# A change to a kernel

A Trainium2 kernel in raw Bass. Each change is traced through the code before it is run; then its result is given, and at the end why.

## The inputs

From the reference program:

~~~python
D_MODEL = 1024
BATCH = 1
SEQ = 256
DEPTH = 1
DEC_BATCH = 8
DEC_SEQ = 1
PAST_LEN = 256
PAGE_SIZE = 128
H_A = 4
DK_A = 128
DV_A = 128
W_A = H_A * DV_A
HGRN_CHUNK = 64
H_B = 4
DK_B = 64
DV_B = 2 * DK_B
QK_B = H_B * 2 * DK_B
W_B = H_B * DV_B
Q_BLOCK = 128
NEG_INF = -1e30
N_EXPERTS = 32
TOP_K = 4
D_FF = D_MODEL
SWIGLU_LIMIT = 7.0
SWIGLU_ALPHA = 1.702
MOE_BLOCK = 128
EPS = 1e-6
IN_SPLITS = (W_A, 2 * W_A, 3 * W_A, 4 * W_A, 4 * W_A + QK_B, 4 * W_A + 2 * QK_B,
             4 * W_A + 2 * QK_B + W_B, 4 * W_A + 2 * QK_B + W_B + D_MODEL)
D_IN = 4 * W_A + 2 * QK_B + W_B + 2 * D_MODEL
kernel_name = 'hgrn2_diffattn_moe_decoder_step'
~~~

The reference program's inputs, by name, type and shape:

~~~text
x_prompt: float32 [1, 256, 1024]
x_sample: float32 [8, 1, 1024]
cache_k: float32 [1, 20, 128, 4, 128]
cache_v: float32 [1, 20, 128, 4, 128]
state_hgrn: float32 [1, 8, 4, 128, 128]
page_table: int32 [8, 2]
c_prompt: float32 [1, 1024]
c_sample: float32 [8, 1024]
w_mod: float32 [1, 1024, 6144]
b_mod: float32 [1, 6144]
g_pre_mix: float32 [1, 1024]
g_post_mix: float32 [1, 1024]
g_pre_ffn: float32 [1, 1024]
g_post_ffn: float32 [1, 1024]
w_in: float32 [1, 1024, 5632]
hgrn_lb: float32 [2, 512]
g_hgrn: float32 [1, 4, 128]
lam_q1: float32 [1, 64]
lam_k1: float32 [1, 64]
lam_q2: float32 [1, 64]
lam_k2: float32 [1, 64]
g_subln: float32 [1, 128]
w_proj_a: float32 [1, 512, 1024]
w_proj_b: float32 [1, 512, 1024]
w_out: float32 [1, 1024, 1024]
w_router: float32 [1, 1024, 32]
b_router: float32 [1, 32]
w_gate_up: float32 [1, 32, 1024, 2048]
b_gate_up: float32 [1, 32, 2048]
w_down: float32 [1, 32, 1024, 1024]
b_down: float32 [1, 32, 1024]
~~~

## The kernel

This version passes the check below. Parts that the changes do not touch are left out, as marked.

~~~python
# ... lines 1 to 3 stand in the diff
import concourse.bass as bass
from concourse import mybir
F32 = mybir.dt.float32
BF16 = mybir.dt.bfloat16
I32 = mybir.dt.int32
U32 = mybir.dt.uint32
ALU = mybir.AluOpType
ACT = mybir.ActivationFunctionType
AX = mybir.AxisListType.X
P = 128
D = 1024
KC = D // P
TP = 256
NS = 8
T = TP + NS
NCH = 3
# ... lines 20 to 27 left out
E = 32
TOPK = 4
M = 32
MAXB = E + T * TOPK // M + 1
LIMIT = 7.0
ALPHA = 1.702
SIG_MAX = 1.0 / (1.0 + math.exp(-ALPHA * LIMIT))
EPS = 1e-6
LAM_INIT = 0.2
# ... lines 37 to 46 stand in the diff
                ("sbias", PAST + 1), ("pair", 32), ("selt", NS), ("maps", 2), ("lamc", 2), ("valid", 2)]
CONST = {}
_at = 0
for _n, _w in CONST_WIDTHS:
    CONST[_n] = (_at, _w)
    _at += _w
NCONST = _at
def constants():
    c = np.zeros((P, NCONST), np.float32)
    def put(name, a):
        at, w = CONST[name]
        c[: a.shape[0], at:at + w] = a
    p = np.arange(P)
    put("ident", np.eye(P))
    put("ones", np.ones((P, P)))
# ... lines 62 to 92 left out
UNITS = [("sc", i) for i in range(4)]
_mods = [("mod", g, k) for g in (1, 2) for k in range(KC)]
MODS_AFTER = 4 * [0] + 4 * [1] + 6 * [2] + 8 * [0]
for _i, _u in enumerate(IN_ORDER):
    for _half in range(2):
        UNITS.append(("in", _u, _half))
        _n = MODS_AFTER[2 * _i + _half]
# ... lines 100 to 103 left out
AUX_ORDER = ["vt"] + [f"xt{k}" for k in range(KC)] + """
# ... lines 105 to 108 left out
AUX_ORDER += "lp sm0 lc sm1 xs rt2 xa0 xa1 l0 rt0 xb0 xb1 l1 rt1".split()
CHUNKS = [2, 0, 1]
AUX = {n: i for i, n in enumerate(AUX_ORDER)}
PROJ_ORDER = [n for u in IN_ORDER for n in IN_NAMES[u]]
PROJ = {n: i for i, n in enumerate(PROJ_ORDER)}
NPROJ = len(PROJ_ORDER)
def build(nc, a, o):
    ctx = ExitStack()
    with ctx:
        def sb(name, shape, dt=F32):
            return ctx.enter_context(nc.sbuf_tensor(name, shape, dt))
        sems = {}
        def S(name):
# ... lines 122 to 128 stand in the diff
        at = 12 * SLOT
        for n, w in (("x", NCH * D), ("gates", 2 * KC * T), ("agT", H * T), ("va", 2 * W), ("vb", 2 * W), ("vas", W),
                     ("vbs", W), ("lamv", 256), ("cT", KC * 32), ("vrows", P), ("VTs", 72), ("VT", P)):
            low[n] = big[:, at:at + w]
            at += w
        assert at <= 9 * UNIT, at
        x = low["x"].rearrange("p (c d) -> p c d", c=NCH)
# ... lines 136 to 141 left out
        lamv = low["lamv"].rearrange("p (i n) -> p i n", i=4)
        cT = low["cT"].rearrange("p (k r) -> p k r", k=KC)
# ... lines 144 to 153 stand in the diff
        tok = sb("tok", [P, W])
        biases = sb("biases", [96, 2 * D], BF16)
        sel = sb("sel", [96, E], BF16)
        zeros = sb("zeros", [96, P], BF16)
        small = sb("small", [P, 672])
        A1 = sb("A1", [P, KC, 9])
        SH1 = sb("SH1", [P, KC, 9])
        A2 = sb("A2", [P, KC, 9])
        SH2 = sb("SH2", [P, KC, 9])
        tab = sb("tab", [1, E + 2], I32)
        used_tab = sb("used_tab", [1, E], I32)
        pgt = sb("pgt", [1, NS * NPG], I32)
# ... lines 166 to 169 left out
        def C(name, rows=P):
            at, w = CONST[name]
# ... lines 172 to 182 left out
        at = base + 4096 + H * T
        KT_ = late[:, at:at + H * T].rearrange("p (h t) -> p h t", h=H)
        ET_rows = late_tile(6, 2 * W).rearrange("p (c n) -> p c n", c=2)
        pa_tile = [late[:, base + 4096:base + 4096 + SLOT].rearrange("p (h n) -> p h n", h=H),
# ... lines 187 to 216 left out
        sh_pieces = late[:, 0:4 * SLOT].rearrange("p (i k n) -> p i k n", i=4, k=2)
# ... lines 218 to 222 left out
        wr = sb("wr", [P, KC, E])
# ... lines 224 to 238 left out
        at = 0
        for n, w in (("ssq", 3), ("rs", 3), ("lb", 12), ("omlb", 4), ("lam", 8), ("egl", 16), ("nm", 16),
                     ("l", 16), ("r", 16), ("snm", 1), ("sl", 1), ("sr", 1), ("top", 24), ("idx", 24),
                     ("idf", 24), ("ge", 12), ("gs", 3), ("gr", 3), ("g", 12), ("grel", 12),
                     ("nb", 32), ("incl", 32), ("cmp", 32), ("first", NCH), ("y2", 6), ("vaT", 32), ("vbT", 32),
                     ("osa", 32), ("osb", 32), ("gsl", 1), ("coef", 1), ("s2", 6), ("rs2", 3), ("lcon", 2 * E)):
            sm[n] = (at, w)
            at += w
        assert at <= 672, at
        def sv(n, lo=0, hi=None, rows=P, r0=0):
            s, w = sm[n]
            return small[r0:rows, s + lo:s + (w if hi is None else hi)]
        mo = {}
# ... lines 252 to 266 stand in the diff
        mask = cst[:, dead + 896:dead + 992].rearrange("p (c e) -> p c e", c=NCH)
        lg = cst[:, dead + 992:dead + 1088].rearrange("p (c e) -> p c e", c=NCH)
        picked = cst[:, dead + 1088:dead + 1472].rearrange("p (c k e) -> p c k e", c=NCH, k=TOPK)
        place = mo["Pm"].rearrange("p (c e) -> p c e", c=NCH)
        mo["eqG"] = cst[:, dead + 1088:dead + 1472]
        mo["Pg"] = cst[:, dead + 512:dead + 608]
        x1_last = modf[:, 0:D]
        squares = cst[:, dead:dead + 512]
        ffn_scale = [(0, 768, attf), (768, D, C("sbias")[:, 0:256])]
# ... lines 276 to 282 stand in the diff
            return tile[32 * j + 32 - NS:32 * j + 32, :].rearrange("t (u w) -> t u w", u=4)
        def own_cols_of(rows, j):
            return rows.rearrange("t (u g w) -> t g u w", u=4, g=4)[:, j]
        def x1_of(c):
            return x1_last if c == 1 else G[:, 1, :]
# ... lines 288 to 305 stand in the diff
            return PB[5 + (AUX[name] + 1) % 3]
        rows_of = [P, P, NS]
        def after_unit(n):
            u = UNITS[n]
            if u[0] == "mod":
# ... lines 311 to 313 left out
            if u[0] == "in" and u[1] == FIRST:
                return "aux_full", AUX["r4"] + 1
# ... lines 316 to 324 left out
        @block.sync
# ... lines 326 to 343 stand in the diff
                             (vrows[VC + 8:VC + 72, :], a["c_sample"].rearrange("a (k p) -> (a k) p", p=P)),
                             (cst[:, 0:P + E], a["consts"][:, 0:P + E])):
                sp.dma_start(dst, src).then_inc(S("small_loaded"), 16)
            sp.dma_start(x[:, 0:2, :], a["x_prompt"][0].rearrange("(c p) d -> p c d", p=P)).then_inc(S("x_loaded"), 16)
            for n, u in enumerate(UNITS):
                if n >= 4:
                    sem, value = after_unit(n - 4)
                    sp.wait_ge(S(sem), value)
# ... lines 352 to 354 left out
                if u[0] == "mod":
                    src = wmod[:, u[2], u[1] * 2048:(u[1] + 1) * 2048]
                elif u[0] == "sc":
                    src = wmod[:, 2 * u[1]:2 * u[1] + 2, D:2 * D]
                    dst = dst.rearrange("p (k n) -> p k n", k=2)
                elif u[0] == "in":
                    src = win[:, :, u[1] * 512 + u[2] * 256:u[1] * 512 + (u[2] + 1) * 256]
                    dst = dst.rearrange("p (k n) -> p k n", k=KC)
                elif u[0] == "pb":
# ... lines 364 to 368 left out
                    dst = dst.rearrange("p (k n) -> p k n", k=2)
# ... lines 370 to 376 stand in the diff
                    load_unit(0)
                    sp.wait_ge(S("out_stored"), 32)
                    sp.wait_ge(S("oa_gated"), 1)
                    load_unit(8)
            sp.wait_ge(S("merge_full"), 2 * KC)
            sp.wait_ge(S("st_stored"), 16)
            for h in range(2):
                sp.wait_ge(S(f"s0_{h}_stored"), 32)
            for n in range(1, 4):
                load_unit(n)
            sp.wait_ge(S("merge_free"), 2 * KC)
            load_unit(7)
            load_unit(6)
            sp.wait_ge(S("wo_half_used"), 1)
            load_unit(4)
            sp.wait_ge(S("yo_full"), 5)
            load_unit(5)
            sp.wait_ge(S("x_spilled"), 16 * 5)
            sp.wait_ge(S("h2_ready"), 2)
# ... lines 396 to 416 stand in the diff
                cols = slice(j * 256, (j + 1) * 256)
                sp.dma_start(x1r[32 * j:32 * j + NS, 2, 0:256], x_spill[TP:T, cols]).then_inc(S("x1_back"), 16)
                sp.dma_start(g2r[32 * j:32 * j + NS, 1, 0:256], g_rows[1, 1:9, cols]).then_inc(S("g2_loaded"), 16)
            for j in range(2):
                sp.wait_ge(S("final_ready"), 3)
                sp.dma_start(o[1][:, 0, j * 256:(j + 1) * 256], outr[32 * j:32 * j + NS, 2, 0:256]
                             ).then_inc(S("samples_stored"), 16)
            sp.wait_ge(S("samples_stored"), 64)
        @block.gpsimd
        def _(pool):
            pool.dma_start(pgt[0:1, :], a["page_table"].rearrange("(a b) n -> a (b n)", a=1)).then_inc(S("pg_loaded"), 16)
            pool.dma_start(mod[0:4, 0, :].rearrange("j (s n) -> j s n", s=2),
# ... lines 429 to 435 stand in the diff
                pool.dma_start(mod[32 * j:32 * j + 9, 1:3, :], src).then_inc(S("bmod_loaded"), 16)
            for i, n in enumerate(("lam_q1", "lam_k1", "lam_q2", "lam_k2")):
                pool.dma_start(lamv[:, i, :], bass.AP(a[n].tensor, 0, [[0, P], [1, 64]])).then_inc(S("lam_loaded"), 16)
            pool.dma_start(bias_f[:, 0:2 * D], a["b_gate_up"][0]).then_inc(S("bias_loaded"), 16)
            for j in range(4):
                g = a["g_post_mix"] if j < 2 else a["g_post_ffn"]
                src = bass.AP(g.tensor, (j % 2) * 512, [[0, 32], [1, 512]])
                pool.dma_start(gpost[32 * j:32 * j + 32, :], src).then_inc(S("gpost_loaded"), 16)
            for j in range(2):
                src = bass.AP(a["g_pre_ffn"].tensor, j * 512, [[0, 32], [1, 512]])
                pool.dma_start(gpre[32 * j:32 * j + 32, :], src).then_inc(S("gpost_loaded"), 16)
            pool.dma_start(wr[:, :, :], a["w_router"][0].rearrange("(k p) e -> p k e", p=P)).then_inc(S("wr_loaded"), 16)
# ... lines 448 to 451 left out
            def pages(b, dst, cache, sem):
                for g in range(NPG):
                    page = pool.value_load(pgt[0:1, b * NPG + g:b * NPG + g + 1], min_val=0,
                                           max_val=a["cache_k"].shape[1] - 1)
# ... lines 456 to 488 left out
            for which, (g, first) in enumerate(((1, 0), (2, 2), (1, 2), (2, 0))):
                for i in range(2):
                    j = first + i
                    pool.dma_start(g_rows[which, :, i * 512:(i + 1) * 512],
                                   mod[32 * j:32 * j + 9, g, :]).then_inc(S("rows_stored"), 16)
# ... lines 494 to 499 left out
            pool.memset(wide[:, 2 * D:3 * D], 0.0).then_inc(S("zeroed"), 1)
# ... lines 501 to 517 left out
            for j in range(4):
                pool.dma_start(own_cols_of(x_spill[TP:T, :], j), own_rows(sx1, j)).then_inc(S("x_spilled"), 16)
            pool.wait_ge(S("x1_half"), 2)
            pool.dma_start(x_spill[0:P, :], x1_of(0)).then_inc(S("x_spilled"), 16)
            pool.wait_ge(S("x1_half"), 4)
            pool.dma_start(x_spill[P:TP, :], x1_last).then_inc(S("last_spilled"), 16)
# ... lines 524 to 531 stand in the diff
                                   ).then_inc(S("bdown_loaded"), 16)
        @block.tensor
        def _(pe):
            def begin(name):
                if AUX[name] >= 3:
                    pe.wait_ge(S("aux_free"), AUX[name] - 2)
                return aux(name)
            def full(mm):
                mm.then_inc(S("aux_full"), 1)
            def unit(*key):
                n = UNIT_AT[key]
                pe.wait_ge(S(f"piece{n % 4}_landed"), 16 * (n // 4 + 1))
# ... lines 544 to 553 left out
            def first_bias(bank, kind):
                pe.wait_ge(S("bmod_loaded"), 16)
                for j in range(4):
                    pe.matmul(bank[32 * j:32 * j + 32, 0:256], ident[0:4, j:j + 1].to_broadcast([4, 32]),
                              mod[0:4, 0, kind * 256:(kind + 1) * 256], start=True, stop=False,
# ... lines 559 to 562 left out
            def first_mods(bank, i, kind):
                if i == 0 and kind == 0:
                    first_bias(bank, kind)
# ... lines 566 to 572 stand in the diff
                        mm = pe.matmul(bank[32 * j:32 * j + 32, 0:256], cT[:, 2 * i + k, :], w[:, k, j * 256:(j + 1) * 256],
                                       start=False, stop=(i == 3 and k == 1))
# ... lines 575 to 581 left out
            def first_cols(name, kind):
                pe.wait_ge(S("mod_free" if kind == 0 else "sc_rows"), 1)
                bank = begin(name)
                for q in range(2):
                    mm = tr(bank[:, q * P:(q + 1) * P], mod[:, 0, kind * 256 + q * P:kind * 256 + (q + 1) * P])
# ... lines 587 to 739 left out
            def outer(pair, b):
                banks = [begin(f"ou{2 * pair + i}{b}") for i in range(2)]
                pe.wait_ge(S("aux_free"), AUX["kks"] + 1)
# ... lines 743 to 767 left out
            def out_b(h):
                bank = begin(f"ob{h}")
                pe.wait_ge(S("aux_free"), AUX[f"pt{h}"] + 1)
# ... lines 771 to 819 left out
            def logit_const_parts():
                bank = begin("lp")
                pe.wait_ge(S("wr_loaded"), 32)
                pe.wait_ge(S("aux_free"), AUX["mt1"] + 1)
# ... lines 824 to 868 left out
            def branch(name, src, first):
                for s in range(KC):
                    if first + s == 2:
                        head_sums("a", ETf)
# ... lines 873 to 879 stand in the diff
                        pe.wait_ge(S("merge_free"), i - 3)
# ... lines 881 to 888 left out
            branch("pa", OA, KC)
# ... lines 890 to 912 left out
            def samples_T():
                bank = begin("xs")
                pe.wait_ge(S("h2_ready"), 1)
# ... lines 916 to 918 left out
            def sample_logits():
# ... lines 920 to 922 left out
                for q in range(2):
                    for j in range(4):
                        at = (4 * q + j) * E
# ... lines 926 to 975 left out
            cols = [GU[:, c * E:(c + 1) * E] for c in range(NCH)]
# ... lines 977 to 982 left out
                pe.matmul(cols[c], C("ones", 32), mask[0:32, 2, :], start=True, stop=False, tile_position=(0, 0))
# ... lines 984 to 991 left out
            pe.matmul(sums, C("ones", 32), mask[0:32, 2, :], start=True, stop=False, tile_position=(0, 0))
# ... lines 993 to 995 left out
            pe.matmul(cols[1], C("tri"), mask[:, 1, :], start=False, stop=True).then_inc(S("counts_full"), 1)
            pe.matmul(sums, C("ones"), mask[:, 1, :], start=False, stop=True).then_inc(S("counts_full"), 1)
            def down_biases():
                pe.wait_ge(S("bdown_loaded"), 16 * 8)
                pe.wait_ge(S("gate_T_ready"), 1)
                for c in range(2):
                    for half in range(2):
                        for j in range(4):
                            rows = slice(32 * j, 32 * j + 32)
                            pe.matmul(acc(c, half)[rows, :], gate_T[rows, c * E:(c + 1) * E], b_down[half][rows, :],
                                      start=False, stop=False, tile_position=(32 * j, 32 * j))
                for j in range(4):
                    rows = slice(32 * j, 32 * j + 32)
# ... lines 1009 to 1011 left out
            def groups(row):
                return row.rearrange("p (t u h j c) -> p t j h u c", t=2, u=2, h=2, j=2)
            def gather():
# ... lines 1015 to 1019 left out
                for j in range(4):
                    rows = slice(32 * j, 32 * j + 32)
# ... lines 1022 to 1025 left out
            def scatter_prompt(last, chunks=(0, 1)):
                for c in chunks:
                    for half in range(2):
                        rows = slice(64 * half + 32 * c, 64 * half + 32 * c + 32)
# ... lines 1030 to 1032 left out
            def scatter_samples(last):
                for j in range(4):
                    rows = slice(32 * j, 32 * j + 32)
                    mm = pe.matmul(ACC2[32 * j:32 * j + NS, 0:256], mo["PgT"][rows, TP:T],
                                   mo["y"][rows, (j % 2) * 256:(j % 2 + 1) * 256], start=False, stop=last,
                                   tile_position=(32 * j, 32 * j))
                mm.then_inc(S("scattered"), 1)
            def gates_T():
                for c in range(2):
                    for j in range(4):
                        pe.matmul(GU[32 * j:32 * j + 32, c * P:(c + 1) * P], mo["Pg"][:, c * M:(c + 1) * M],
                                  ident, start=True, stop=True, tile_position=(0, 32 * j))
                for j in range(4):
                    mm = pe.matmul(GU[32 * j:32 * j + 32, TP:T], mo["Pg"][0:32, 2 * M:3 * M], C("selt", 32),
                                   start=True, stop=True, tile_position=(0, 32 * j))
                mm.then_inc(S("gates_turned"), 1)
            def gate_up(e, b):
                    pe.wait_ge(S("xT_ready"), b + 1)
                    pe.wait_ge(S("pgT_ready"), b + 1)
# ... lines 1052 to 1065 stand in the diff
                    pe.wait_ge(S("y_ready"), b + 1)
                    gather()
                    scatter_prompt(False)
                    scatter_samples(False)
                    pe.wait_ge(S("pg_ready"), b + 1)
                    pe.wait_ge(S("gu_free"), b + 1)
# ... lines 1072 to 1092 stand in the diff
            pe.wait_ge(S("h2_ready"), NCH)
            gather()
            pe.wait_ge(S("aux_free"), AUX["rt1"] + 1)
# ... lines 1096 to 1119 left out
            for j in range(4):
                rows = slice(64 * (j // 2), 64 * (j // 2) + 64)
# ... lines 1122 to 1125 left out
            for c in range(2):
                for half in range(2):
                    rows = slice(64 * half, 64 * half + 64)
# ... lines 1129 to 1136 left out
        def _(act):
# ... lines 1138 to 1162 left out
            for k in range(KC):
                act.wait_ge(S("aux_full"), AUX[f"xt{k}"] + 1)
                act.wait_ge(S("aux_free"), AUX[f"xt{k}"])
# ... lines 1166 to 1175 left out
            def prompt_exp(h, m):
                i = 2 * h + m
                act.wait_ge(S("s_ready"), i + 1)
                for q, (lo, hi) in enumerate(((0, P), (P, 3 * P))):
# ... lines 1180 to 1182 left out
            def take_rows(name, dst):
                for c in range(2):
                    do(act.activation(dst[:, c, :], bank(f"{name}{c}")[:, :], ACT.Copy), "proj_free")
                if name == "va":
                    act.wait_ge(S("aux_full"), AUX["vbT"] + 1)
                do(act.activation(tok[:, :], bank(f"{name}s")[:, :], ACT.Copy), "proj_free")
# ... lines 1189 to 1195 stand in the diff
            act.wait_ge(S("lam_dots"), 1)
            do(act.activation(sv("lam", 2, 4), sv("lam", 0, 2), ACT.Exp), "lam_exp")
# ... lines 1198 to 1235 left out
            act.wait_ge(S("aux_free"), AUX["ob3"] + 1)
# ... lines 1237 to 1249 left out
            act.wait_ge(S("aux_free"), AUX["na0"])
            for i in range(3):
                act.wait_ge(S("aux_full"), AUX[f"na{i}"] + 1)
# ... lines 1253 to 1260 left out
            def x1_square(c, i):
                act.wait_ge(S("x1_half"), 2 * c + i + 1)
                cols = slice(i * 512, (i + 1) * 512)
                do(act.activation(squares[:, :], x1_of(c)[:, cols], ACT.Square,
                                  accum_out=sv("s2", 2 * c + i, 2 * c + i + 1)), "squares_ready")
            def sum_root(name, c, at):
                act.wait_ge(S("squares_summed"), at)
                do(act.activation(sv(name, c, c + 1), sv(name, c, c + 1), ACT.Sqrt, scale=1.0 / D,
                                  bias=eps[:, :]), "roots_ready")
            def group_root(name, bank):
                act.wait_ge(S("aux_full"), AUX[bank] + 1)
                act.wait_ge(S("aux_free"), AUX[bank])
                do(act.activation(sv(name, 2, 3), aux(bank)[:, 0:1], ACT.Sqrt, scale=1.0 / D, bias=eps[:, :]), "samples_act")
                act.nop().then_inc(S("aux_free"), 1)
            def x1T_copy(c, i, name):
                act.wait_ge(S("aux_full"), AUX[name] + 1)
                act.wait_ge(S("aux_free"), AUX[name])
# ... lines 1278 to 1280 left out
            def parts_copy(c):
                act.wait_ge(S("aux_full"), AUX[f"l{c}"] + 1)
                act.wait_ge(S("aux_free"), AUX[f"l{c}"])
# ... lines 1284 to 1287 left out
            act.wait_ge(S("aux_full"), AUX["lp"] + 1)
            act.wait_ge(S("aux_free"), AUX["lp"])
# ... lines 1290 to 1297 left out
            act.wait_ge(S("aux_full"), AUX["xs"] + 1)
# ... lines 1299 to 1316 left out
            x1T_copy(1, 1, "xb1")
            parts_copy(1)
            act.wait_ge(S("P_ready"), 1)
            do(act.activation(places.rearrange("p c e -> p (c e)"), GU[:, 0:NCH * E], ACT.Copy), "samples_act")
            for step, c in enumerate(CHUNKS):
# ... lines 1322 to 1336 stand in the diff
            act.wait_ge(S("scattered"), nblocks + 1)
            do(act.activation(out_sq[:, 0:256], ACC2[:, 0:256], ACT.Square, accum_out=sv("y2", 4, 5)), "m2_ready")
            for c in range(2):
                act.wait_ge(S("scattered"), nblocks + 2 + c)
                for half in range(2):
                    if half:
                        act.wait_ge(S("gain_read"), 2 * c + 2)
                    do(act.activation(out_sq, acc(c, half), ACT.Square,
                                      accum_out=sv("y2", 2 * c + half, 2 * c + half + 1)), "m2_ready")
            def root(c):
                act.wait_ge(S("m2_summed"), c + 1)
                do(act.activation(sv("rs", c, c + 1), sv("ssq", c, c + 1), ACT.Sqrt, scale=1.0 / D,
# ... lines 1349 to 1367 left out
        def _(dve):
# ... lines 1369 to 1373 left out
            def bank(name):
                dve.wait_ge(S("aux_full"), AUX[name] + 1)
                return aux(name)
            def ts(out, in_, s1, s2, op0, op1=None, sem="dve_link"):
                do(dve.tensor_scalar(out, in_, s1, s2, op0, op1) if op1 is not None
                   else dve.tensor_scalar(out, in_, s1, None, op0), sem)
# ... lines 1380 to 1441 left out
            dve.wait_ge(S("aux_free"), AUX["mt0"])
            free()
            tt(hT[:, :, TP:T], hT[:, :, TP:T], A1[:, :, 1:9], ALU.mult)
            for k in range(KC):
                ts(hT[:, k, 0:TP], hT[:, k, 0:TP], A1[:, k, 0:1], None, ALU.mult, sem="hT_ready")
# ... lines 1447 to 1461 left out
            for k in range(KC):
                ts(hT[:, k, 0:TP], hT[:, k, 0:TP], SH1[:, k, 0:1], None, ALU.add, sem="hT_ready")
# ... lines 1464 to 1478 left out
            for i in range(2):
                cols = slice(i * D, (i + 1) * D)
# ... lines 1481 to 1497 left out
            def biased(h, m):
                i = 2 * h + m
                b = bank(f"sc{h}{m}")
                at, _w = CONST["bias"]
# ... lines 1502 to 1507 left out
            def difference(h):
# ... lines 1509 to 1512 left out
                for q, (lo, hi) in enumerate(((0, P), (P, 3 * P))):
                    r0, r1 = sv("r", 4 * h + q, 4 * h + q + 1), sv("r", 4 * h + 2 + q, 4 * h + 3 + q)
# ... lines 1515 to 1640 left out
            def head_sum(branch, msf):
                for i in range(3):
                    cols = slice(i * 352, (i + 1) * 352)
# ... lines 1644 to 1710 left out
            def y_gain(c, i):
                dve.wait_ge(S("squares_ready"), 4 * c + i + 1)
                dve.wait_ge(S("g1_loaded"), 48)
                cols = slice(i * 512, (i + 1) * 512)
# ... lines 1715 to 1719 left out
            def residual(c):
                dve.wait_ge(S("roots_ready"), 2 * c + 1)
                do(dve.reciprocal(sv("rs", c, c + 1), sv("rs", c, c + 1)))
                for i in range(2):
                    cols = slice(i * 512, (i + 1) * 512)
# ... lines 1725 to 1737 left out
            def h2_rows(c):
                for lo, hi, row in ffn_shift:
                    stt(xn[:, c, lo:hi], xn[:, c, lo:hi], sv("rs2", c, c + 1), row, ALU.mult, ALU.add)
                dve.nop().then_inc(S("h2_ready"), 1)
            def read_logits(c):
                stt(lg[:, c, :], bank(f"rt{c}")[:, 0:E], sv("rs2", c, c + 1), sv("lcon", 0, E), ALU.mult, ALU.add)
                dve.wait_ge(S("aux_free"), AUX[f"rt{c}"])
# ... lines 1745 to 1756 left out
            def top_less(c):
                ts(sv("gr", c, c + 1), sv("top", 8 * c, 8 * c + 1), -1.0, None, ALU.mult, sem="top_ready")
# ... lines 1759 to 1767 left out
            dve.wait_ge(S("aux_free"), AUX["lc"])
# ... lines 1769 to 1808 left out
            pos = GU[:, 0:NCH * E].rearrange("p (c e) -> p c e", c=NCH)
# ... lines 1810 to 1812 left out
            do(dve.scalar_tensor_tensor(P3, C("iota_slot").unsqueeze(1).to_broadcast([P, NCH, M]), 1.0,
                                        sv("first").unsqueeze(2).to_broadcast([P, NCH, M]), ALU.add, ALU.is_equal), "P_ready")
            over = mo["eq"][:, 0:9 * E].rearrange("p (e s) -> p e s", e=E)
            dve.wait_ge(S("counts_full"), 2)
            tt(over, DN[:, 0:E].unsqueeze(2).to_broadcast([P, E, 9]),
               C("steps").unsqueeze(1).to_broadcast([P, E, 9]), ALU.is_gt)
            do(dve.tensor_reduce(sv("nb"), over, AX, ALU.add))
            do(dve.tensor_tensor_scan(sv("incl"), C("ones")[:, 0:E], sv("nb"), 0.0, ALU.mult, ALU.add))
            do(dve.memset(tab[0:1, :], 0))
            dve.wait_ge(S("gathered"), 1)
# ... lines 1823 to 1829 stand in the diff
            do(dve.memset(mo["y"], 0.0), "y_ready")
            dve.nop().then_inc(S("gates_turned"), 1)
            tt(sv("cmp"), sv("incl"), sv("nb"), ALU.subtract)
            dve.wait_ge(S("samples_act"), 7)
            stt(place, sv("cmp").unsqueeze(1).to_broadcast([P, NCH, E]), float(M), places, ALU.mult, ALU.add)
            tt(picked, onehot, place.unsqueeze(2).to_broadcast([P, NCH, TOPK, E]), ALU.mult)
            do(dve.tensor_reduce(sv("grel"), picked.rearrange("p c k e -> p (c k) e"), AX, ALU.add))
            ts(sv("grel", 2 * TOPK, 3 * TOPK), sv("grel", 2 * TOPK, 3 * TOPK), C("valid")[:, 1:2], None, ALU.add)
            do(dve.tensor_tensor(eq3, iota, g3, ALU.is_equal))
            for step, c in enumerate(CHUNKS):
                dve.wait_ge(S("ge_ready"), step + 1)
                do(dve.reciprocal(sv("gs", c, c + 1), sv("gs", c, c + 1)))
                ts(sv("ge", 4 * c, 4 * c + 4), sv("ge", 4 * c, 4 * c + 4), sv("gs", c, c + 1), None, ALU.mult)
                pick = picked[:, c, :, :]
                tt(pick, onehot[:, c, :, :], sv("ge", 4 * c, 4 * c + 4).unsqueeze(2).to_broadcast([P, TOPK, E]), ALU.mult)
# ... lines 1845 to 1851 stand in the diff
                dve.tensor_tensor(eqG3, eq3, ge3, ALU.mult).then_inc(S("eqG_ready"), 1)
                dve.tensor_scalar(sv("grel"), sv("grel"), float(-M), None, ALU.add).then_inc(S("grel_moved"), 1)
# ... lines 1854 to 1857 left out
                dve.wait_ge(S("gathered"), b + 1)
# ... lines 1859 to 1880 stand in the diff
                expert_block(b)
                dve.wait_ge(S("y_copied"), b + 1)
                for j in range(4):
                    rows, other = slice(32 * j, 32 * j + 32), slice(32 * (j ^ 1), 32 * (j ^ 1) + 32)
                    mm = dve.tensor_tensor(mo["y"][rows, :], DN[rows, :], mo["y_part"][other, :], ALU.add)
# ... lines 1886 to 1889 left out
            def gained(c, half):
                cols = slice(half * 512, (half + 1) * 512)
                tt(outr[:, c, cols], acc(c, half), g2r[:, 0, cols], ALU.mult, "gain_read")
# ... lines 1893 to 1934 left out
~~~

## The check

Each version is built for the chip and then run in the instruction-level simulator with its race detector on. The run must end, and the outputs must be finite and agree with the reference within bounds. A version can fail by a data race, a semaphore race, a deadlock, NaN or inf, wrong values, a read of memory that it has not written, or a refusal by the build. The simulator fills memory that was never written with NaN and refuses most reads of bytes that still belong to an earlier tile.

## Change 1, to the kernel above

~~~diff
--- before.py
+++ after.py
@@ -1,3 +1,4 @@
+import collections
 import math
 from contextlib import ExitStack
 import numpy as np
@@ -37,10 +38,26 @@
 NEG = -1e30
 SLOT = 2048
 UNIT = 4096
-NSLOT = 10
+HALF = 2048
+NHALF = 21
+NFIRST = 10
 NU = 6
 NLOAD = E * NU
-LAST_ROWS = [(0, 2), (2, 3), (3, 4)]
+def half_place(m):
+    return (m + 1) % NHALF
+def in_halves(n):
+    return n >= NFIRST and (n % NU == 4 or half_place(2 * n + 1) == 0 or n == NLOAD - 1)
+HALF_LANDED = {}
+_count = collections.Counter({"part0_landed": 2, "part1_landed": 2, "part2_landed": 1})
+for _n in range(NLOAD):
+    _count[f"w{_n % NFIRST}_landed"] += 1
+    HALF_LANDED[2 * _n] = (f"w{_n % NFIRST}_landed", 16 * _count[f"w{_n % NFIRST}_landed"])
+    HALF_LANDED[2 * _n + 1] = HALF_LANDED[2 * _n]
+    if in_halves(_n) and _n < NLOAD - 1:
+        _name = f"part{_count['halves'] % 3}_landed"
+        _count["halves"] += 1
+        _count[_name] += 1
+        HALF_LANDED[2 * _n + 1] = (_name, 16 * _count[_name])
 D_IN = 5632
 CONST_WIDTHS = [("ident", 128), ("onehot_e", E), ("ones", 128), ("tri", 128), ("iota_slot", M), ("iota_e", E),
                 ("steps", 9), ("slot", 1), ("causal", 128), ("bias", H * 384), ("scan", T),
@@ -122,7 +139,11 @@
             if name not in sems:
                 sems[name] = ctx.enter_context(nc.semaphore(name))
             return sems[name]
-        big = sb("big", [P, (NSLOT - 1) * UNIT])
+        halves = sb("halves", [P, NHALF * HALF + KC * T + 2 * D - UNIT])
+        mod = halves[:, 0:1536].rearrange("p (g n) -> p g n", g=3)
+        gpost = halves[:, 1536:HALF]
+        big = halves[:, HALF:HALF + (NFIRST - 1) * UNIT]
+        hTG = halves[:, (NHALF - 2) * HALF:]
         late = big[:, 0:8 * SLOT]
         ring = big[:, 8 * SLOT:12 * SLOT]
         low = {}
@@ -144,10 +165,7 @@
         vrows, VTs, VT = low["vrows"], low["VTs"], low["VT"]
         cst = sb("cst", [P, NCONST])
         wide = sb("wide", [P, NCH * D])
-        hTG = sb("hTG", [P, KC * T + 2 * D])
         hT = hTG[:, 0:KC * T].rearrange("p (k t) -> p k t", k=KC)
-        mod = sb("mod", [P, 3, 512])
-        gpost = sb("gpost", [P, 512])
         gpre = sb("gpre", [P, 512])
         G = hTG[:, KC * T:KC * T + 2 * D].rearrange("p (s n) -> p s n", s=2)
         att_even = sb("att", [P, 2, 384])
@@ -252,15 +270,17 @@
         modf = mod[:, :, :].rearrange("p g n -> p (g n)")
         attf = att_even[:, :, :].rearrange("p m n -> p (m n)")
         dead, _w = CONST["bias"]
-        mo["glu"], mo["lin"], mo["sig"] = (modf[0:64, i * 512:(i + 1) * 512] for i in range(3))
-        act_rows = modf[:, 2 * 512:2 * 512 + 256]
+        at, w = CONST["ones"]
+        mo["lin"] = cst[:, at:at + 256]
+        mo["sig"] = wide[:, 2 * D + 256:2 * D + 512]
         mo["y"] = tok[:, :]
         mo["y_part"] = cst[:, CONST["scan"][0] - 64:CONST["scan"][0] + 448]
         mo["eq"] = attf[:, 0:NCH * TOPK * M]
         mo["Pm"] = attf[:, 384:384 + NCH * M]
         mo["PgT"] = attf[:, 480:480 + T]
-        b_down = [modf[:, 0:512], gpost[:, :]]
-        gate_T = wr[:, :, :].rearrange("p k e -> p (k e)")[:, 0:NCH * E]
+        b_down = [gpre[:, :], wide[:, 2 * D + 512:3 * D]]
+        gate_T, places = (wr[:, :, :].rearrange("p k e -> p (k e)")[:, i * NCH * E:(i + 1) * NCH * E] for i in range(2))
+        places = places.rearrange("p (c e) -> p c e", c=NCH)
         mo["xT"] = cst[:, dead:dead + 256]
         mo["actT"] = cst[:, dead + 256:dead + 512]
         onehot = cst[:, dead + 512:dead + 896].rearrange("p (c k e) -> p c k e", c=NCH, k=TOPK)
@@ -276,7 +296,6 @@
         ffn_shift = [(0, 512, tok[:, :]), (512, D, gpost[:, :])]
         sh2, sx1, sgain, sscale = (wide[:, 2 * D + 256 * i:2 * D + 256 * (i + 1)] for i in range(4))
         lparts = wide[:, 2 * D + 512:2 * D + 768].rearrange("p (c t) -> p c t", c=2)
-        places = wide[:, 2 * D + 768:2 * D + 768 + NCH * E].rearrange("p (c e) -> p c e", c=NCH)
         sshift, h2sT = modf[:, 1024:1280], modf[:, 1280:1536]
         wr_s = gpre[:, 0:KC * E]
         def own_rows(tile, j):
@@ -288,18 +307,19 @@
         x1r = big[:, 3 * UNIT:3 * UNIT + NCH * D].rearrange("p (c d) -> p c d", c=NCH)
         g2r = big[:, 4 * UNIT:4 * UNIT + 2 * D].rearrange("p (s d) -> p s d", s=2)
         outr = big[:, 5 * UNIT:5 * UNIT + NCH * D].rearrange("p (c d) -> p c d", c=NCH)
-        out_sq = big[:, 2 * UNIT:2 * UNIT + 512]
+        out_sq = big[:, 6 * UNIT:6 * UNIT + 512]
         acc_of = {(0, 0): PB[0], (0, 1): PB[1], (1, 0): PB[2], (1, 1): PB[3]}
         GU = PB[4]
         DN, MISC, ACC2 = (PB[5 + ((AUX["rt1"] + 2) + i) % 3] for i in range(3))
         def acc(c, half):
             return acc_of[c, half][:, :]
-        def unit_slot(n):
-            if n % NSLOT == NSLOT - 1:
-                return hTG[:, 0:UNIT]
-            return big[:, (n % NSLOT) * UNIT:(n % NSLOT + 1) * UNIT]
-        def unit_landed(n):
-            return S(f"w{n % NSLOT}_landed"), 16 * (n // NSLOT + 1)
+        def half_tile(m):
+            return halves[:, half_place(m) * HALF:(half_place(m) + 1) * HALF]
+        def unit_tile(n):
+            return halves[:, half_place(2 * n) * HALF:half_place(2 * n) * HALF + UNIT]
+        def half_landed(m):
+            name, value = HALF_LANDED[m]
+            return S(name), value
         def slot(i):
             return ring[:, i * SLOT:(i + 1) * SLOT]
         def aux(name):
@@ -326,18 +346,21 @@
         def _(sp):
             wmod = a["w_mod"][0].rearrange("(k p) n -> p k n", p=P)
             win = a["w_in"][0].rearrange("(k p) n -> p k n", p=P)
-            def load_unit(n):
+            def unit_of(n):
                 e, u = n // NU, n % NU
                 if u < 4:
-                    src = a["w_gate_up"][0, e, u * 2 * P:(u + 1) * 2 * P, :].rearrange("(p r) n -> p (r n)", r=2)
-                else:
-                    src = a["w_down"][0, e, (u - 4) * 4 * P:(u - 3) * 4 * P, :].rearrange("(p r) n -> p (r n)", r=4)
-                sp.dma_start(unit_slot(n), src).then_inc(unit_landed(n)[0], 16)
+                    return a["w_gate_up"][0, e, u * 2 * P:(u + 1) * 2 * P, :].rearrange("(p r) n -> p (r n)", r=2)
+                return a["w_down"][0, e, (u - 4) * 4 * P:(u - 3) * 4 * P, :].rearrange("(p r) n -> p (r n)", r=4)
+            def load_unit(n):
+                sp.dma_start(unit_tile(n), unit_of(n)).then_inc(half_landed(2 * n)[0], 16)
+            def load_half(m):
+                cols = slice((m % 2) * HALF, (m % 2 + 1) * HALF)
+                sp.dma_start(half_tile(m), unit_of(m // 2)[:, cols]).then_inc(half_landed(m)[0], 16)
             def load_pa():
                 w = a["w_proj_a"][0].rearrange("(h p) n -> p h n", p=P)
                 sp.wait_ge(S("self_ready"), 1)
                 sp.wait_ge(S("pd_ready"), H)
-                sp.dma_start(pa_tile[0], w[:, :, 0:512]).then_inc(S("pa0_landed"), 16)
+                sp.dma_start(pa_tile[0], w[:, :, 0:512]).then_inc(S("part2_landed"), 16)
                 sp.wait_ge(S("ms_ready"), 1)
                 sp.dma_start(pa_tile[1], w[:, :, 512:1024]).then_inc(S("pa1_landed"), 16)
             for dst, src in ((vrows[VC:VC + 8, :], a["c_prompt"].rearrange("a (k p) -> (a k) p", p=P)),
@@ -370,7 +393,7 @@
                 sp.dma_start(dst, src).then_inc(S(f"piece{n % 4}_landed"), 16)
                 if u == ("in", FIRST, 1):
                     for i in range(4):
-                        sp.dma_start(sh_pieces[:, i, :, :], wmod[:, 2 * i:2 * i + 2, 0:D]).then_inc(S(f"sh{i // 2}_landed"), 16)
+                        sp.dma_start(sh_pieces[:, i, :, :], wmod[:, 2 * i:2 * i + 2, 0:D]).then_inc(S(f"part{i // 2}_landed"), 16)
                 if u == ("wo", 1):
                     sp.wait_ge(S("s0_ready"), H)
                     sp.wait_ge(S("oF_ready"), 1)
@@ -396,21 +419,30 @@
             sp.wait_ge(S("x1_half"), 4)
             sp.wait_ge(S("aux_full"), AUX["l1"] + 1)
             load_unit(9)
+            sp.wait_ge(S("last_spilled"), 16)
+            sp.wait_ge(S("h2_ready"), NCH)
+            load_half(2 * NFIRST)
             sp.wait_ge(S("tab_ready"), 1)
-            for n in range(NSLOT, NLOAD):
-                e, u = (n - NSLOT) // NU, (n - NSLOT) % NU
-                if n == NSLOT or u == 0:
-                    before = sp.value_load(used_tab[0:1, e:e + 1], min_val=0, max_val=NU * MAXB)
-                sp.wait_ge(S("w_used"), before + (u + 1))
-                if n < NLOAD - 1:
-                    load_unit(n)
-                else:
-                    src = a["w_down"][0, E - 1, 4 * P:8 * P, :].rearrange("(p r) n -> p (r n)", r=4)
-                    for i, (r0, r1) in enumerate(LAST_ROWS):
-                        cols = slice(r0 * D, r1 * D)
-                        sp.dma_start(unit_slot(n)[:, cols], src[:, cols]).then_inc(S(f"piece{i}_landed"), 16)
-            before = sp.value_load(used_tab[0:1, E - 2:E - 1], min_val=0, max_val=NU * MAXB)
-            sp.wait_ge(S("w_used"), before + NU)
+            user = -1
+            for n in range(NFIRST, NLOAD):
+                for m in range(2 * n, 2 * n + 2):
+                    if m < NHALF or (m % 2 == 0 and not in_halves(n)):
+                        continue
+                    e, h = (m - NHALF) // (2 * NU), (m - NHALF) % (2 * NU)
+                    if e != user:
+                        user = e
+                        before = sp.value_load(used_tab[0:1, e:e + 1], min_val=0, max_val=2 * NU * MAXB)
+                    sp.wait_ge(S("w_used"), before + (h + 1))
+                    if not in_halves(n):
+                        load_unit(n)
+                    elif m < 2 * NLOAD - 1:
+                        load_half(m)
+                    else:
+                        for i in range(2):
+                            sp.dma_start(half_tile(m)[:, i * D:(i + 1) * D], unit_of(n)[:, (2 + i) * D:(3 + i) * D]
+                                         ).then_inc(S(f"piece{i}_landed"), 16)
+            before = sp.value_load(used_tab[0:1, E - 2:E - 1], min_val=0, max_val=2 * NU * MAXB)
+            sp.wait_ge(S("w_used"), before + 2 * NU)
             sp.dma_start(x1r[:, 0:2, :], x_spill[0:TP, :].rearrange("(c p) d -> p c d", p=P)).then_inc(S("x1_back"), 16)
             sp.dma_start(g2r[:, 0, :], bass.AP(g_rows.tensor, 9 * D, [[0, P], [1, D]])).then_inc(S("g2_loaded"), 16)
             for j in range(4):
@@ -429,7 +461,7 @@
                            bass.AP(a["b_mod"].tensor, 0, [[256, 4], [D, 2], [1, 256]])).then_inc(S("bmod_loaded"), 16)
             pool.memset(mod[:, 1:3, :], 0.0).then_inc(S("zeroed"), 1)
             pool.wait_ge(S("hT_ready"), KC)
-            pool.wait_ge(S("sh1_landed"), 32)
+            pool.wait_ge(S("part1_landed"), 32)
             pool.wait_ge(S("zeroed"), 1)
             for j in range(4):
                 src = bass.AP(a["b_mod"].tensor, 2048 + j * 512, [[0, 9], [2048, 2], [1, 512]])
@@ -524,8 +556,7 @@
             pool.wait_ge(S("cst_loaded"), 16)
             pool.tensor_copy(sel[:, :], C("onehot_e", 96)).then_inc(S("sel_ready"), 1)
             pool.wait_ge(S("h2_ready"), NCH)
-            pool.wait_ge(S("aux_full"), AUX["xb1"] + 1)
-            pool.wait_ge(S("last_spilled"), 16)
+            pool.wait_ge(S("aux_full"), AUX["rt1"] + 1)
             for j in range(4):
                 for half in range(2):
                     pool.dma_start(b_down[half][32 * j:32 * j + 32, :], a["b_down"][0, :, half * 512:(half + 1) * 512]
@@ -566,7 +597,7 @@
                 if kind:
                     w = unit("sc", i).rearrange("p (k n) -> p k n", k=2)
                 else:
-                    pe.wait_ge(S(f"sh{i // 2}_landed"), 32)
+                    pe.wait_ge(S(f"part{i // 2}_landed"), 32)
                     w = sh_pieces[:, i, :, :]
                 for k in range(2):
                     for j in range(4):
@@ -873,7 +904,7 @@
                     if name == "pb":
                         w = unit(name, s // 4).rearrange("p (h n) -> p h n", h=H)
                     else:
-                        pe.wait_ge(S(f"pa{s // 4}_landed"), 16)
+                        pe.wait_ge(S("part2_landed" if s < 4 else "pa1_landed"), 16)
                         w = pa_tile[s // 4]
                     i = first + s
                     if i >= 4:
@@ -1052,14 +1083,12 @@
                     for j in range(4):
                         pe.matmul(GU[32 * j:32 * j + 32, :], sel[:, e:e + 1].to_broadcast([96, M]), groups(biases[:, :])[:, j // 2, j % 2],
                                   start=True, stop=False)
-                    for u in range(4):
-                        pe.wait_ge(*unit_landed(e * NU + u))
-                        w = unit_slot(e * NU + u)
-                        for r in range(2):
-                            for j in range(4):
-                                mm = pe.matmul(GU[32 * j:32 * j + 32, :], mo["xT"][:, (2 * u + r) * M:(2 * u + r + 1) * M],
-                                               groups(w[:, r * 2 * D:(r + 1) * 2 * D])[:, j // 2, j % 2],
-                                               start=False, stop=(u == 3 and r == 1))
+                    for k in range(8):
+                        m = 2 * NU * e + k
+                        pe.wait_ge(*half_landed(m))
+                        for j in range(4):
+                            mm = pe.matmul(GU[32 * j:32 * j + 32, :], mo["xT"][:, k * M:(k + 1) * M],
+                                           groups(half_tile(m))[:, j // 2, j % 2], start=False, stop=(k == 7))
                         mm.then_inc(S("w_used"), 1)
             def rest(e, b):
                     pe.wait_ge(S("P_ready"), b + 2)
@@ -1072,21 +1101,19 @@
                     pe.wait_ge(S("sig_ready"), b + 1)
                     gates_T()
                     pe.wait_ge(S("actT_ready"), b + 1)
-                    for u in range(2):
-                        in_pieces = e * NU + 4 + u == NLOAD - 1
+                    for k in range(4):
+                        m = 2 * NU * e + 8 + k
+                        in_pieces = m == 2 * NLOAD - 1
                         if not in_pieces:
-                            pe.wait_ge(*unit_landed(e * NU + 4 + u))
-                        w = unit_slot(e * NU + 4 + u)
-                        for r in range(4):
+                            pe.wait_ge(*half_landed(m))
+                        for r in range(2):
                             if in_pieces:
-                                for i, (r0, _r1) in enumerate(LAST_ROWS):
-                                    if r == r0:
-                                        pe.wait_ge(S(f"piece{i}_landed"), 16 * (len(UNITS[i::4]) + 1))
+                                pe.wait_ge(S(f"piece{r}_landed"), 16 * (len(UNITS[r::4]) + 1))
                             for half in range(2):
-                                j = 2 * half + r % 2
-                                mm = pe.matmul(DN[32 * j:32 * j + 32, :], mo["actT"][:, (4 * u + r) * M:(4 * u + r + 1) * M],
-                                               w[:, r * D + half * 512:r * D + (half + 1) * 512],
-                                               start=(u == 0 and r < 2), stop=(u == 1 and r >= 2))
+                                j = 2 * half + r
+                                mm = pe.matmul(DN[32 * j:32 * j + 32, :], mo["actT"][:, (2 * k + r) * M:(2 * k + r + 1) * M],
+                                               half_tile(m)[:, r * D + half * 512:r * D + (half + 1) * 512],
+                                               start=(k == 0), stop=(k == 3))
                         mm.then_inc(S("w_used"), 1)
             add_zeros(2)
             pe.wait_ge(S("P_ready"), 1)
@@ -1189,7 +1216,7 @@
             for j in range(H):
                 take(QT, "bq", j, scale=0.125)
                 if j == 1:
-                    act.wait_ge(S("sh1_landed"), 32)
+                    act.wait_ge(S("part1_landed"), 32)
                     act.dma_start(cst[:, P + E:], a["consts"][:, P + E:]).then_inc(S("cst_loaded"), 16)
             for j in range(H):
                 take(KT_, "bk", j)
@@ -1322,15 +1349,17 @@
                 act.wait_ge(S("top_ready"), step + 1)
                 do(act.activation(sv("ge", 4 * c, 4 * c + 4), sv("top", 8 * c, 8 * c + 4), ACT.Exp,
                                   bias=sv("gr", c, c + 1), accum_out=sv("gs", c, c + 1)), "ge_ready")
-            act.wait_ge(S("last_spilled"), 16)
             act.wait_ge(S("tab_ready"), 1)
             nblocks = act.value_load(tab[0:1, E:E + 1], min_val=1, max_val=MAXB)
             with act.Fori(0, nblocks) as b:
-                act.wait_ge(S("w_used"), b * NU + 4)
-                act.activation(mo["sig"], GU[0:64, :], ACT.Sigmoid, scale=ALPHA).then_inc(S("sig_ready"), 1)
+                act.wait_ge(S("w_used"), b * 2 * NU + 8)
+                for h in range(2):
+                    sig = act.activation(mo["sig"][64 * h:64 * h + 64, :], GU[0:64, h * 256:(h + 1) * 256], ACT.Sigmoid,
+                                         scale=ALPHA)
+                sig.then_inc(S("sig_ready"), 1)
                 act.wait_ge(S("gates_turned"), b + 2)
                 act.activation(mo["PgT"], GU[:, 0:T], ACT.Copy).then_inc(S("pgT_ready"), 1)
-                act.wait_ge(S("w_used"), b * NU + NU)
+                act.wait_ge(S("w_used"), b * 2 * NU + 2 * NU)
                 act.wait_ge(S("y_ready"), b + 1)
                 act.activation(mo["y_part"], DN[:, :], ACT.Copy).then_inc(S("y_copied"), 1)
             do(act.activation(sv("sl"), eps[:, :], ACT.Sqrt))
@@ -1823,7 +1852,7 @@
             dve.transpose(mo["xT"], MISC[:, 0:256]).then_inc(S("xT_ready"), 1)
             copy(tab[0:1, 1:E + 1], sv("incl", rows=1))
             ts(tab[0:1, E + 1:E + 2], sv("incl", E - 1, E, rows=1), -1.0, None, ALU.add)
-            ts(used_tab[0:1, :], sv("incl", rows=1), -1.0, float(NU), ALU.add, ALU.mult)
+            ts(used_tab[0:1, :], sv("incl", rows=1), -1.0, float(2 * NU), ALU.add, ALU.mult)
             dve.nop().then_inc(S("tab_ready"), 1)
             top_less(0)
             top_less(1)
@@ -1845,7 +1874,6 @@
                 do(dve.tensor_reduce(lg[:, c, :], pick.rearrange("p k e -> p e k"), AX, ALU.add))
             do(dve.transpose(gate_T, lg.rearrange("p c e -> p (c e)")))
             dve.nop().then_inc(S("gate_T_ready"), 1)
-            dve.wait_ge(S("last_spilled"), 16)
             nblocks = dve.value_load(tab[0:1, E:E + 1], min_val=1, max_val=MAXB)
             before_last = dve.value_load(tab[0:1, E + 1:E + 2], min_val=1, max_val=MAXB)
             def expert_block(b):
@@ -1859,22 +1887,24 @@
                 dve.tensor_reduce(P3, eq_sum, AX, ALU.add).then_inc(S("P_ready"), 1)
                 dve.wait_ge(S("gates_turned"), b + 1)
                 dve.tensor_reduce(Pg3, eqG_sum, AX, ALU.add).then_inc(S("pg_ready"), 1)
-                dve.wait_ge(S("w_used"), b * NU + 4)
-                dve.tensor_scalar(mo["lin"], GU[64:128, :], 1.0 + LIMIT, 1.0 - LIMIT, ALU.min, ALU.max
-                                  ).then_inc(S("lin_ready"), 1)
+                dve.wait_ge(S("w_used"), b * 2 * NU + 8)
+                for h in range(2):
+                    lin = dve.tensor_scalar(mo["lin"][64 * h:64 * h + 64, :], GU[64:128, h * 256:(h + 1) * 256],
+                                            1.0 + LIMIT, 1.0 - LIMIT, ALU.min, ALU.max)
+                lin.then_inc(S("lin_ready"), 1)
                 dve.wait_ge(S("lin_ready"), b + 1)
                 dve.wait_ge(S("sig_ready"), b + 1)
-                dve.scalar_tensor_tensor(mo["lin"], GU[0:64, :], LIMIT, mo["lin"], ALU.min, ALU.mult
-                                         ).then_inc(S("gu_free"), 1)
+                for h in range(2):
+                    rows = slice(64 * h, 64 * h + 64)
+                    lin = dve.scalar_tensor_tensor(mo["lin"][rows, :], GU[0:64, h * 256:(h + 1) * 256], LIMIT,
+                                                   mo["lin"][rows, :], ALU.min, ALU.mult)
+                lin.then_inc(S("gu_free"), 1)
                 dve.wait_ge(S("gu_free"), b + 1)
-                for h in range(2):
-                    cols = slice(h * 256, (h + 1) * 256)
-                    mm = dve.scalar_tensor_tensor(act_rows[64 * h:64 * h + 64, :], mo["sig"][:, cols], SIG_MAX,
-                                                  mo["lin"][:, cols], ALU.min, ALU.mult)
-                mm.then_inc(S("act_ready"), 1)
+                dve.scalar_tensor_tensor(mo["lin"], mo["sig"], SIG_MAX, mo["lin"], ALU.min, ALU.mult
+                                         ).then_inc(S("act_ready"), 1)
                 dve.wait_ge(S("act_ready"), b + 1)
                 dve.transpose(mo["actT"].rearrange("p (k m) -> p k m", m=M),
-                              act_rows.rearrange("p (u i r) -> p u r i", u=2, r=4)).then_inc(S("actT_ready"), 1)
+                              mo["lin"].rearrange("p (u i r) -> p u r i", u=2, r=4)).then_inc(S("actT_ready"), 1)
                 dve.wait_ge(S("gathered"), b + 2)
                 dve.transpose(mo["xT"], MISC[:, 0:256]).then_inc(S("xT_ready"), 1)
             with dve.Fori(0, before_last) as b:
~~~

### Trace

1. The diff, in order.
- Constants: `NSLOT` and `LAST_ROWS` go. `HALF`, `NHALF=21`, `NFIRST=10`, `half_place`, `in_halves` and the `HALF_LANDED` table (semaphores `w0..w9`, `part0..2`) come.
- Memory: `big`, `hTG`, `mod` and `gpost` become views of one tensor `halves`.
- Expert buffers: `lin` moves to the `ones`/`tri` constants, `sig` to `wide[:, 2D+256:2D+512]`, `b_down` to `gpre` and `wide[:, 2D+512:3D]`, `places` to `wr`; `glu` and `act_rows` go; `out_sq` moves to unit place 6.
- SP: `load_half`, an early load of half 20, and a loop over halves with a distance of 21 halves.
- Renames: `sh0/sh1` become `part0/part1`, `pa0` becomes `part2`.
- Pool: the `b_down` load waits for `rt1` in place of `xb1` and `last_spilled`.
- PE, ACT, DVE: `w_used` counts 12 per block instead of 6; the GLU runs on 128 rows by 256 columns; ACT and DVE lose their `last_spilled` waits.

2. Space. Old words per partition: 36,864 + 4,160 + 1,536 + 512 = 43,072. New: 21·2048 + 2,112 + 2,048 − 4,096 = 43,072, or 172,288 bytes both times. `big` ends at 2,048 + 36,864 = 38,912 = 19·2048, where `hTG` begins, with 4,160 words left. The layout fits exactly.

3. Places. Half 0 is at place 1, so unit n below 10 is at places 2n+1 and 2n+2; unit 9 is at 19 and 20, the first 4,096 words of `hTG`, as before. Half 20 is at place 0, which is `mod` plus `gpost`. Unit 20 has halves 40 (place 20) and 41 (place 0); `in_halves(20)` is true, so no whole-unit tile wraps. Unit 10 has 10 % 6 = 4 and is split too. The indexing closes.

4. Is half 20 loaded over live data? Place 0 holds `x1_last`, `sshift`, `h2sT` and `gpost`. SP has waited for `aux_full` through `l1`, which follows `xb1` and `rt2` in `AUX_ORDER`, then `last_spilled` 16 and `h2_ready` 3. The transposes, the spill and `h2_rows` are behind those waits. This closes for the readers printed.

5. Landing counts. `part0` and `part1` start at 2 and `part2` at 1, matching two `sh_pieces` DMAs each and one `pa_tile[0]` DMA. Unit 10's second half raises `part0` to 48, unit 16's `part1` to 48, unit 20's `part2` to 32, unit 22's `part0` to 64. Half 45 (unit 22) waits for use of half 24, after half 21 was waited for. The `part` rotation is sound here.

6. The `w` semaphores. Line: `HALF_LANDED[2 * _n] = (f"w{_n % NFIRST}_landed", 16 * ...)`. Unit 0 targets `w0` at 16; the first half of unit 10 targets `w0` at 32. The old loop loaded unit 10 only after `w_used >= before + 1`, that is after PE had waited for `w0 >= 16` and used unit 0. What now lies between the two increments?
- `load_unit(0)` is issued on SP beside the `wo` load.
- `load_half(2 * NFIRST)` waits for `last_spilled` and `h2_ready`, and then increments `w0` by 16. It precedes even `tab_ready` and every `w_used` wait.
- PE waits for `w0 >= 16` in `gate_up`, at `pe.wait_ge(*half_landed(m))` with m = 0.
None of SP's printed waits before this load names `w0` or a use of unit 0. `x1_half`, `l1`, `h2_ready` and `last_spilled` come from work that does not read expert weights.

7. Can the same SP queue provide the order? The Trainium skill's DMA page says completion is not FIFO per issuing engine, that each DMA's 16 arrives from independent engines, and that two DMAs in flight on one semaphore can satisfy a wait before the earlier one has landed; it asks for one semaphore per in-flight slot. So, where SP does not know that unit 0 has landed, `w0 >= 16` can be met by increments of half 20 mixed with those of unit 0. In time unit 0 is much older and probably has landed, so values would likely be right; the ordering after PE's wait is nevertheless absent. The finding is a likely semaphore race on `w0`.

8. Does it recur in the steady loop? A split unit's even half m waits for use of half m − 21. For unit 16, m = 32 waits for half 11, e = 0, h = 11, `before + 12`. It increments `w6`, shared with unit 6, whose halves are 12 and 13. PE has used half 11 but has not yet waited for half 12. The same gap exists. For a whole unit, such as 11, the loop skips the even half and waits for half 23 − 21 = 2, the first half of unit 1, so `w1` has been waited for. Only split units are exposed. The last, unit 191, is split: half 382 on `w1` waits for half 361, while unit 181 starts at half 362, so it is exposed as well.

9. Does `load_half(20)` overtake a wait that comes earlier in PE's program? The printed PE lines wait for `w0` only through `half_landed`, for unit 0 in `gate_up`, which also waits for `xT_ready`. Lines 1096 to 1119, which include the block loop, are left out; for SP to be ordered after PE's wait, one of SP's own waits would have to follow a `w0` wait, and PE's printed `h2_ready` NCH wait stands before them, together with `gather()`. `rt1` is not something SP waits for here. That order is not restored.

10. `w_used` and `used_tab`. Values are 12·(incl − 1), PE increments once per half, 8 for gate/up and 4 for down; ACT and DVE wait for `b * 12 + 8`, and ACT for `b * 12 + 12`. First block 8 and 12, second 20 and 24. The table, multiplier `2 * NU`, agrees.

11. GLU geometry. `lin` rows 0–63 receive columns 0–255 and rows 64–127 columns 256–511 of GU rows 64–127; `sig` has the same split of GU rows 0–63. Each output starts at 0 or 64. `lin * min(sig, SIG_MAX)` then has the layout that `act_rows` had, and the transpose takes it unchanged. The in-place multiply has two SBUF inputs at partition 0. GU is read by DVE after `sig_ready`, so ACT and DVE are ordered for that read; DVE's first read of GU has only `w_used` before it, as ACT's has, so that pair was concurrent before the change too, and the Trainium skill treats reads against reads in one bank and quadrant as collisions. GU rows 0–63 (ACT) and 64–127 (DVE) are different quadrants, so this closes.

12. `sig` shares bytes with `sx1`, which a Pool DMA reads under `x_spilled`. ACT's first `sig` write waits for `w_used >= 8`, hence units 0–3, loaded before SP's `x_spilled` wait. An order could stand in left-out lines; the printed ones show none. This is a second, possible fault, later than the `w0` wait since it needs eight halves used.

13. `lin` overwrites `ones` and `tri`. The count matmuls precede the first block, and the scan reads `ones` before `tab_ready`. Later uses would be in omitted lines, so nothing is charged.

14. Ranking. The missing order on `w0` exists on every schedule and is met at PE's first weight wait; the `sx1` question comes later and is less certain. The forecast is a semaphore race: the early half of unit 10 increments `w0` while the wait for unit 0 on the same semaphore has not been passed.

Verdict before the run: it fails with a semaphore race (chance of passing: 20 in 100).

### Result

The version failed with a data race.

~~~text
RaceCondition: Single-core race (core 0)
WRITE(wide) without proper synchronization with prior op READ(wide) that updates x_spilled to 16, but this WRITE only waited on x_spilled >= 0. The prior op is SDMA packets on SWDGE queue 0 (qPoolDynamic) engines 8,9,10,11,12,13,14,15 (#104 on engine 0).
Prior Instruction I-1938 :  PL DMACopy wait:S[sx1_ready]>=1 out=[dt.float32@x_spill_set+262144:[[256, 32], [1, 1], [1, 64]]] in=[dt.float32@wide_set+76032:[[3072, 8], [64, 4], [1, 64]]] queue=qPoolDynamic mode=Copy oob_is_err=True cce_op=AluOpType.bypass single_packet=False ant_dge_precooked=False  update:S[x_spilled]+=16
Current Instruction I-8090 : ACT Activation wait:S[w_used]>=R[Activation_tmp_8087] out=[dt.float32@wide_set+2304:[[3072, 64], [1, 256]]] in=[dt.float32@PB4_set:[[512, 64], [1, 256]], 0, 1.702, 0] func=ActivationFunctionType.Sigmoid 
~~~

## Trying a fix

Step 12 found this. I-1938 is the Pool read of `sx1`; I-8090 is ACT's first `sig` write, with `x_spilled >= 0` known. ACT must wait for all five spills, 80, before its loop; DVE's dropped wait guarded no buffer that it still writes.

~~~diff
--- before.py
+++ after.py
@@ -1350,4 +1350,5 @@
                 do(act.activation(sv("ge", 4 * c, 4 * c + 4), sv("top", 8 * c, 8 * c + 4), ACT.Exp,
                                   bias=sv("gr", c, c + 1), accum_out=sv("gs", c, c + 1)), "ge_ready")
+            act.wait_ge(S("x_spilled"), 16 * 5)
             act.wait_ge(S("tab_ready"), 1)
             nblocks = act.value_load(tab[0:1, E:E + 1], min_val=1, max_val=MAXB)
~~~

The four sample spills and one prompt spill raise `x_spilled` to 80, the count SP already awaits, so every packet reading `sx1` precedes every `sig` write. Pool's spills need nothing from the block loop, so no deadlock is expected. The new places of `b_down` and `lin` may hide another race, likely only in left-out readers. The `w` semaphores of split units remain a risk, though the run got past the wait on `w0`. Chance of passing: 77 in 100.

The patched version failed with a semaphore race.

~~~text
SemaphoreRace: PE (I-3604) waits for semaphore $119 w0_landed >= 32, which can be met by SP (I-184) (incremented it to 32) and also by SP (I-251) (incremented it to 48): on hardware the wait may pass after either.
~~~

### A second try, on top of the first

The first fault is gone: no race on `wide` is reported, and another one that it hid now shows. The message's PE wait, `w0_landed >= 32`, is for half 20 of unit 10. I-184 raises `w0` to 32; I-251, raising it to 48, is the first half of unit 20. `in_halves(20)` holds, so `load_half(40)` waits only for use of half 40 − 21 = 19, the half before 20. It thus follows neither PE's wait nor, by any wait of SP, the landing of half 20. Introducing `load_half` set this off; steps 6 and 8 found this gap, there on `w0 >= 16` and `w6`. SP must see the previous load on that semaphore land before adding to it. Inside `load_half` one wait covers every split unit, including half 20 itself and half 382.

~~~diff
--- before.py
+++ after.py
@@ -355,4 +355,6 @@
                 sp.dma_start(unit_tile(n), unit_of(n)).then_inc(half_landed(2 * n)[0], 16)
             def load_half(m):
+                sem, landed = half_landed(m)
+                sp.wait_ge(sem, landed - 16)
                 cols = slice((m % 2) * HALF, (m % 2 + 1) * HALF)
                 sp.dma_start(half_tile(m), unit_of(m // 2)[:, cols]).then_inc(half_landed(m)[0], 16)
~~~

For half 40 SP now waits for `w0 >= 32`, so the increment to 48 follows those that PE's wait counts. Every previous load is already issued by SP and needs nothing later, so no deadlock arises. The `part` counts minus 16 are 32, 32 and 16 at first, as the earlier loads leave them. Whole units already wait for use of their predecessor's first half. A later fault in the final stage may still be hidden. Chance of passing: 84 in 100.

The patched version passed the check.

The run confirms that both faults are gone in the simulator; the patched version was not run on a chip. The two waits cure them. On odd halves the second wait is redundant: PE has already waited for the previous load on that `part` semaphore, and SP's wait for a use comes after that. A test on `m % 2 == 0` would leave it out. The even half of a split unit is now held until the previous load on its semaphore has landed. No run flagged `w0 >= 16` or `w6`, so the waits of halves 20 and 32 are not proven necessary. Neither "must" of the two tries is strict: another order of the write after the reads, or of the increment after PE's wait, would do as well.

## Why change 1 failed

Moving `sig` put an ACT write on the bytes of `sx1`, so that write must be ordered after the DMA reads that the first message names. The patch does this with their full completion count; the Trainium skill's DMA page agrees that only the full count shows a transfer done. A later DMA can give the order too: within one ring a later packet's write comes after an earlier packet's read. Pool issues the spill behind `last_spilled` after these reads, from 128 partitions, so the wait that ACT lost likely ordered them as well. Before the change `sig` lay at `modf[0:64, 1024:1536]`, and no printed expert-block write touched `sx1`. On a chip the order is equally missing; whether the late write would ever overtake the read is not run.

The second rule is for a wait for at least a count: an increment that it did not count is safe when ordered after the wait, or after the increments that it counted. Before the change every unit from `NSLOT` on but the last waited for a use of the unit that had last raised its semaphore.

The trace in hindsight. Step 12 found the very bytes: "`sig` shares bytes with `sx1`, which a Pool DMA reads under `x_spilled`". It also saw that units 0 to 3 precede SP's wait. The error is in step 14, which ranked this below the `w0` finding as "less certain". Nothing printed on ACT waits for `x_spilled`, and the diff itself deletes ACT's only printed spill wait, so this deserved first rank.

Step 14 also claimed the `w0` race "on every schedule" and at PE's first weight wait. The Sigmoid needs `w_used` 8, so PE had passed `w0 >= 16` when the first run stopped, and neither failing run reports that wait. The rule of steps 6 to 8 was nevertheless right: "Only split units are exposed", and the second run reports it at unit 20, a split unit that the trace did not try.

Step 8 likely erred where it says "The same gap exists" of unit 16. PE passed `w6 >= 16` before the wait that the second run reports, and that run does not report `w6`. SP issues `load_unit(6)` before `load_unit(5)`, both to 128 partitions and so on all 16 SDMA engines, and each SDMA engine's part of a DMA's increment lands only after every earlier write from that SDMA engine. PE's wait on `w5` for half 10 thus comes after the increments of unit 6, and half 32 waits for the use of half 11. Half 19 belongs to unit 9, which SP issues before half 20, so it gives half 40 no such order.

To carry over. When a buffer is moved onto another tensor's bytes, list every earlier DMA reader of the new bytes and find what orders the new write after it, for example a wait for its completion count, on the writing engine or on one that this engine waits for, or a wait for a later DMA on the same rings. Look also at what a wait deleted in the same change had ordered. Rank an overlap with no such order first, but mend a shared-semaphore gap too: the first fault may only hide it.
